# A change to a kernel

A Trainium2 kernel in raw Bass. Each change is traced through the code before it is run; then its result is given, and at the end why.

## The inputs

From the reference program:

~~~python
D_MODEL = 2048
BATCH = 1
SEQ = 512
DEPTH = 1
DEC_BATCH = 8
DEC_SEQ = 8
PAST_LEN = 4096
PAGE_SIZE = 128
HEAD_DIM = 128
N_Q_HEADS = 8
N_KV_HEADS = 2
ATTN_W = N_Q_HEADS * HEAD_DIM
KV_W = N_KV_HEADS * HEAD_DIM
LRU_W = D_MODEL // 2
N_LRU_BLOCKS = 8
LRU_BLOCK = LRU_W // N_LRU_BLOCKS
CONV_W = 4
LRU_C = 8.0
MIX_W = ATTN_W + LRU_W
IN_W = ATTN_W + 2 * KV_W + 2 * LRU_W
D_FF = 4 * D_MODEL
WINDOW = 128
ATTN_BLOCK = WINDOW
N_BUCKETS = 32
MAX_DISTANCE = 128
N_META = 16
EPS = 1e-6
kernel_name = "hymba_griffin_swa_sink_hybrid_step"
_drawn_inputs = setup_inputs
def setup_inputs(seed: int = 0) -> dict:
    key = jax.random.key(seed)
    ks = jax.random.split(key, 32)
    f32 = jnp.float32
    def nrm(k, shape, scale):
        return jax.random.normal(k, shape, f32) * scale
    kv_buf = min(WINDOW, PAST_LEN)
    u = jax.random.uniform(ks[15], (DEPTH, LRU_W), f32, 0.9, 0.999)
    a0 = u ** (1.0 / LRU_C)
    lru_lambda = jnp.log(a0) - jnp.log1p(-a0)
    return {
        "x_prompt": nrm(ks[0], (BATCH, SEQ, D_MODEL), 1.0),
        "x_sample": nrm(ks[1], (DEC_BATCH, DEC_SEQ, D_MODEL), 1.0),
        "cache_k_win": nrm(ks[2], (DEPTH, DEC_BATCH, kv_buf, N_KV_HEADS, HEAD_DIM), 1.0),
        "cache_v_win": nrm(ks[3], (DEPTH, DEC_BATCH, kv_buf, N_KV_HEADS, HEAD_DIM), 1.0),
        "state_conv": nrm(ks[4], (DEPTH, DEC_BATCH, CONV_W - 1, LRU_W), 1.0),
        "state_lru": nrm(ks[5], (DEPTH, DEC_BATCH, LRU_W), 0.5),
        "meta_tokens": nrm(ks[6], (N_META, D_MODEL), 1.0),
        "norm_mix_g": 1.0 + nrm(ks[7], (DEPTH, D_MODEL), 0.02),
        "w_in": nrm(ks[8], (DEPTH, D_MODEL, IN_W), D_MODEL ** -0.5),
        "conv_w": nrm(ks[9], (DEPTH, CONV_W, LRU_W), CONV_W ** -0.5),
        "conv_b": nrm(ks[10], (DEPTH, LRU_W), 0.01),
        "w_gate_a": nrm(ks[11], (DEPTH, N_LRU_BLOCKS, LRU_BLOCK, LRU_BLOCK), LRU_BLOCK ** -0.5),
        "b_gate_a": nrm(ks[12], (DEPTH, LRU_W), 0.01),
        "w_gate_x": nrm(ks[13], (DEPTH, N_LRU_BLOCKS, LRU_BLOCK, LRU_BLOCK), LRU_BLOCK ** -0.5),
        "b_gate_x": nrm(ks[14], (DEPTH, LRU_W), 0.01),
        "lru_lambda": lru_lambda,
        "attn_sinks": nrm(ks[16], (DEPTH, N_Q_HEADS), 1.0),
        "rel_bias": nrm(ks[17], (N_BUCKETS, N_Q_HEADS), 0.5),
        "attn_out_g": 1.0 + nrm(ks[18], (DEPTH, ATTN_W), 0.02),
        "rec_out_g": 1.0 + nrm(ks[19], (DEPTH, LRU_W), 0.02),
        "w_out": nrm(ks[20], (DEPTH, MIX_W, D_MODEL), MIX_W ** -0.5),
        "norm_mlp_g": 1.0 + nrm(ks[21], (DEPTH, D_MODEL), 0.02),
        "w_up": nrm(ks[22], (DEPTH, D_MODEL, D_FF), D_MODEL ** -0.5),
        "w_down": nrm(ks[23], (DEPTH, D_FF, D_MODEL), D_FF ** -0.5),
        "final_norm_g": 1.0 + nrm(ks[24], (D_MODEL,), 0.02),
    }
def setup_inputs(seed=0):
    import zlib
    import numpy as np
    out = dict(_drawn_inputs(seed))
    spreads = {}
    factors = {'b_gate_a': 24.069,
     'b_gate_x': 8.0,
     'attn_sinks': 8.0,
     'attn_out_g': 72.186,
     'rec_out_g': 68.452,
     'norm_mlp_g': 13.315,
     'final_norm_g': 22.616}
    for name, (base, spread) in spreads.items():
        noise = np.random.default_rng([zlib.crc32(name.encode()), seed]).standard_normal(out[name].shape)
        drawn = base * np.exp(spread * noise) if base else spread * noise
        out[name] = __import__('jax').numpy.asarray(drawn.astype(out[name].dtype))
    for name, factor in factors.items():
        out[name] = (out[name] * factor).astype(out[name].dtype)
    return out
~~~

## The kernel

This version passes the check below. Parts that the changes do not touch are left out, as marked.

~~~python
from contextlib import ExitStack
import numpy as np
import concourse.bass as bass
from concourse import mybir
F32 = mybir.dt.float32
F32R = mybir.dt.float32r
ALU = mybir.AluOpType
ACT = mybir.ActivationFunctionType
AX = mybir.AxisListType
P = 128
D_MODEL = 2048
SEQ = 512
# ... lines 13 to 32 left out
KT = D_MODEL // P
# ... lines 34 to 39 left out
SLAB_K = 8
SLAB = SLAB_K * P
RING = 4
RAW = 2
SLABS_REC = 2 * NB * 2
SLABS_QKV = (HEADS + 2 * KV) * 2
SLABS_IN = SLABS_REC + SLABS_QKV
SLABS_OUT = KT * 2
S_OUT = SLABS_IN
# ... lines 49 to 58 left out
_COLS = [("g_mix", KT), ("conv_w", CONV_W * NB), ("conv_b", NB), ("b_a", NB), ("b_x", NB), ("lam", NB),
# ... lines 60 to 137 left out
def hymba_layer(nc, weights, x_t, params, consts, rel_bias, onehot, gy_mask, w_gates, cache_kt, cache_v,
# ... lines 139 to 152 left out
        return nc.alloc_sbuf_tensor_at(name, [P] + shape, dt, offset=offset)
    def small(name, shape, dt=F32):
        return sb(name, shape, dt, region(4 * int(np.prod(shape))))
    QUAD = 2 * 7 * HW * 4
    CB = CW * 4
    quads_at = region(QSLOTS * QUAD)
    stage_at = region(4 * CB)
    sums_at = region(CB)
    blocks_at = region(6 * SLAB * 4)
    t2_at = region(SLAB * 4)
    pairs_at = region(3 * 2 * SLAB * 4)
    reg_a = quads_at
    reg_low = reg_a + 2 * KT * TILE
    reg_x = quads_at + 5 * QUAD
    reg_h = quads_at + (QSLOTS - 1) * QUAD
    xact = sb("xact", [2, 2, KT // 2, T], F32R, reg_a)
    def act_tile(lo, k):
        return xact[:, k // 8, lo, k % 8, :]
    ring_at = blocks_at + 3 * SLAB * 4
    w_raw = sb("w_raw", [RAW, SLAB], F32, ring_at)
    ring_at += RAW * SLAB * 4
    w_hi = [sb(f"w_hi{i}", [SLAB_K, P], F32R, ring_at + SLAB * 4 * o) for i, o in enumerate((2, 1, 5, 6))]
    w_lo = [sb(f"w_lo{i}", [SLAB_K, P], F32R, ring_at + SLAB * 4 * o) for i, o in enumerate((3, 4, 0, 7))]
    par = small("par", [NPAR])
    con = small("con", [2, P])
# ... lines 178 to 183 stand in the diff
    quad_in = sb("quad_in", [2, 4, HW], F32, stage_at + CB)
    diff = sb("diff", [4, HW], F32, stage_at + 3 * CB)
    diff_b = sb("diff_b", [4, HW], F32, quads_at + 5 * QUAD)
    late = sb("late", [2, 6, HW], F32, stage_at + CB)
    part = sb("part", [4, HW], F32, sums_at)
    blk = sb("blk", [6, SLAB], F32, blocks_at)
    w_t2 = sb("w_t2", [SLAB], F32, t2_at)
    w_pair = sb("w_pair", [3, 2, SLAB_K, P], F32R, pairs_at)
    ramp = sb("ramp", [3, 4, HW], F32, quads_at + 6 * QUAD)
    fin = sb("fin", [3, 4, HW], F32, quads_at + 3 * QUAD)
    fin_b = sb("fin_b", [3, 4, HW], F32, quads_at + 4 * QUAD)
    fin_sq = sb("fin_sq", [4, HW], F32, stage_at + 2 * CB)
    fin_acc = sb("fin_acc", [4, HW], F32, stage_at + 3 * CB)
    fin_diag = sb("fin_diag", [2, HW], F32, quads_at + 5 * QUAD)
    fin_sum = sb("fin_sum", [2, HW], F32, quads_at + 5 * QUAD + 4 * HW * 4)
    fin_last = sb("fin_last", [4, HW], F32, quads_at + 5 * QUAD + 6 * HW * 4)
    fin_rb = sb("fin_rb", [2, HW], F32, quads_at + 5 * QUAD + 2 * HW * 4)
    def home(v):
        b = HOME[v]
        if b < 2:
            return stage[:, b, :, :]
        if b < 5:
            return ramp[:, b - 2, :, :]
        return fin[:, b - 5, :, :] if b < 8 else fin_b[:, b - 8, :, :]
    top[0] = reg_low
    gate_w = small("gate_w", [2, P])
    conv_out = small("conv_out", [NB, 9, HIST])
    lru_out = small("lru_out", [NB, 1 + DEC_B])
    stat = small("stat", [3, 6, GQ])
    mlp_b = small("mlp_b", [T])
    assert top[0] <= reg_x
    top[0] = reg_x + KT * TILE
    acc = small("acc", [T])
    sq = small("sq", [2, T])
    sp2 = small("sp2", [NB])
    spt = small("spt", [4, NB])
    half_b = small("half_b", [2, NB])
    mlp_a = small("mlp_a", [T])
# ... lines 222 to 260 left out
    raw_landed = [sem(f"raw_landed{i}") for i in range(RAW)]
# ... lines 262 to 271 left out
    lo_ready = sem("lo_ready")
# ... lines 273 to 278 left out
    x_added = sem("x_added")
# ... lines 280 to 282 left out
    diag_ready = sem("diag_ready")
# ... lines 284 to 319 left out
    h_half = sem("h_half")
# ... lines 321 to 360 left out
    def col(name, i=0, n=1):
        a = COL[name][0]
        return par[:, a + i:a + i + n]
# ... lines 364 to 367 left out
    def live(buf, k=None):
        return halves(buf[:, META:T] if k is None else buf[:, k, META:T])
# ... lines 370 to 381 left out
    def h_tile(m):
        return h_f[:, bass.ds(m * TA, TA)] if not isinstance(m, int) else h_res[:, m, :]
# ... lines 384 to 418 left out
    def _(sp):
        def raw_load(i, slot, wait):
            if wait:
                sp.wait_ge(hi_ready, i * RAW + (slot - 1))
                sp.wait_ge(lo_ready, i * RAW + (slot - 1))
            sp.dma_start(w_raw[:, slot, :], weights_v[i, slot]).then_inc(raw_landed[slot], 16)
        weights_v = weights.rearrange("(i j) p n -> i j p n", j=RAW)
# ... lines 426 to 444 left out
        with sp.Fori(2, SLABS // RAW) as i:
            for j in range(RAW):
                raw_load(i, j, True)
        def w_load(v, b):
# ... lines 449 to 454 left out
            elif g == 3:
                sp.wait_ge(hi_ready, SLABS)
                sp.wait_ge(lo_ready, SLABS)
# ... lines 458 to 567 left out
    def _(pe):
        def products(slot, k, buf, kk, first, last, meta=False):
            c0, width = (0, HALF) if meta else (META, HA)
            wh, wl = w_hi[slot][:, k, :], w_lo[slot][:, k, :]
            banks = buf if isinstance(buf, tuple) else (2 * buf, 2 * buf + 1)
# ... lines 573 to 578 left out
        def slab(s, slot, buf, k0, first, last, ready=None, meta=False, head=()):
            pe.wait_ge(hi_ready, s + 1)
            pe.wait_ge(lo_ready, s + 1)
            for k in range(SLAB_K):
                if ready is not None:
                    ready(k)
                ins = products(slot, k, buf, k0 + k, first and k == 0, last and k == SLAB_K - 1, meta)
                if k in head:
                    ins.then_inc(rec_head, 1)
            ins.then_inc(slab_used, 1)
        def group(g, s, slot, buf, meta=False):
            pe.wait_ge(group_out, g - 1)
            slab(s, slot, buf, 0, True, False, meta=meta)
            slab(s + 1, slot + 1, buf, 8, False, True, meta=meta)
# ... lines 593 to 598 left out
        def spread(n, width=TA, bank=5):
            pe.wait_ge(diag_ready, n + 1)
# ... lines 601 to 609 left out
        def gates(n):
            pe.wait_ge(conv_ready, n + 1)
            pe.wait_ge(gate_landed, (n + 1) * 16)
            banks = (0, 1, 6, 7) if isinstance(n, int) and n == 0 else (4, 5, 6, 7)
# ... lines 614 to 618 left out
        def x_sums():
            pe.wait_ge(con_landed, 16)
            pe.wait_ge(x_added, KT - 1)
            token_sums(acc, cols=NORM_X)
        def x_spread():
            pe.wait_ge(diag_ready, 1)
# ... lines 625 to 627 left out
        for k in range(KT):
# ... lines 629 to 633 left out
            for b in range(2):
                s = k // SLAB_K * 2 + b
                if k % SLAB_K == 0:
                    pe.wait_ge(hi_ready, s + 1)
                    pe.wait_ge(lo_ready, s + 1)
# ... lines 639 to 642 left out
                ins = products(s, k % SLAB_K, b, k, k == 0, k == KT - 1, b == 0)
                if k % SLAB_K == SLAB_K - 1:
                    ins.then_inc(slab_used, 1)
        def gates_within(k):
            if k == SLAB_K - 2:
                gates(0)
        slab(4, 0, AHEAD // 2, 0, True, False, ready=gates_within, meta=True)
        slab(5, 1, AHEAD // 2, 8, False, True, meta=True)
# ... lines 651 to 661 left out
        slab(s0, 0, 0, 0, True, False)
# ... lines 663 to 677 left out
        slab(s0 + 1, 1, 0, 8, False, True)
        pe.wait_ge(group_out, g0)
        slab(s0 + 2, 2, 1, 0, True, False)
        pe.wait_ge(v_copied, 3)
        spread(1)
        slab(s0 + 3, 3, 1, 8, False, True)
# ... lines 684 to 740 left out
        def rec_slab(k):
            if k == 0:
                pe.wait_ge(hi_ready, S_OUT + 1)
                pe.wait_ge(lo_ready, S_OUT + 1)
            rec_ready_k(k)
            ins = products(0, k, SPARE, 8 + k, k == 0, k == SLAB_K - 1)
            if k == SLAB_K - 1:
                ins.then_inc(slab_used, 1)
        group(G_OUT - 2, SLABS_IN - 4, 0, 0)
        pe.wait_ge(rb_ready, 2)
        scores(0)
        pe.wait_ge(group_out, G_OUT - 2)
        slab(SLABS_IN - 2, 2, 1, 0, True, False)
        scores(1)
        slab(SLABS_IN - 1, 3, 1, 8, False, True)
        scores(2)
        pe.wait_ge(group_out, G_OUT - 1)
        for u in range(NU):
            turned(u)
            if u == 0:
                pe.wait_ge(group_out, G_OUT)
            if u + 3 == NU_PROMPT:
                pe.wait_ge(qs_ready, KV)
                pe.wait_ge(cache_landed, 32)
            if u + 3 < NU:
                scores(u + 3)
            for k in {NU_PROMPT - 1: (0, 1), NU_PROMPT: (2, 3), NU_PROMPT + 1: (4, 5), NU - 2: (6,), NU - 1: (7,)}.get(u, ()):
                rec_slab(k)
            weighted(u)
# ... lines 770 to 787 stand in the diff
                if b % 2:
                    pe.wait_ge(group_out, j * 2 + (G_OUT + b // 2))
                else:
                    pe.wait_ge(h_half, j * 2 + b // 2)
                slab(j * 4 + S_OUT + b, b, b % 2, 8 - 8 * (b % 2), True, True)
        for i in range(SLABS_OUT - 2 * TURN, SLABS_OUT):
            m = i - (SLABS_OUT - 2 * TURN) + KT - TURN
            if m == KT - TURN:
                pe.wait_ge(h_half, m)
            elif m < KT + 2:
                pe.wait_ge(group_out, G_OUT + m - 1)
            else:
                pe.wait_ge(h_ready, m - 5)
            slab(S_OUT + i, i % RING, i % 2, 0 if i < SLABS_OUT - TURN else 8, True, True,
                 head=HEADS_REC if i == SLABS_OUT - 1 else ())
        def bank_free(v, i):
            if v == 0:
                if i < 4:
                    pe.wait_ge(h_ready, KT - 1 + i // 2)
            elif v >= UP and i in SEEDED:
                pe.wait_ge(seeded, 4 * (v - UP) + SEEDED.index(i) + 1)
            elif i == 0:
                pe.wait_ge(s1_ready, v)
            elif i == 2:
                pe.wait_ge(p4_ready, v)
            else:
                at = {1: 1, 3: 2, 4: 4, 5: 5, 6: 7}[i]
                pe.wait_ge(evac, EV[v - 1] + at)
        def product(v, i, quads, opens, closes):
            wh, wl = w_half(v, i, 0), w_half(v, i, 1)
            sow = not (v >= UP and i in SEEDED)
            for j in quads:
                k, slot = j - window(v)[0], quad_at(v, j)
                for step, (w, lo) in enumerate(((wh, 0), (wh, 1), (wl, 0))):
                    ins = nc.tensor.matmul(ps[:, i, 0:HW], w[:, k, :], quad[:, slot, lo, X_OPERAND[i], :],
# ... lines 823 to 851 left out
        def unit(v):
# ... lines 853 to 857 left out
            for i in range(7):
# ... lines 859 to 865 left out
                if v == 1 and i == 0:
                    pe.wait_ge(diag_ready, 4)
# ... lines 868 to 890 left out
        for half in (1, 0):
            pe.wait_ge(diag_ready, 6 - half)
# ... lines 893 to 895 left out
    def _(act):
        def w_high(s, slot, free=True):
            act.wait_ge(raw_landed[slot % RAW], s * 8 + (16 - 8 * (slot % RAW)))
            if free:
                act.wait_ge(slab_used, s - (RING - 1))
            nc.scalar.activation(w_hi[slot][:, :, :], w_raw[:, slot % RAW, :].rearrange("p (k n) -> p k n", k=SLAB_K),
# ... lines 902 to 908 left out
        def x_high(k):
            nc.scalar.activation(act_tile(0, k)[:, :], x_raw[:, k, :], ACT.Copy, scale=col("g_mix", k))\
                .then_inc(xhi_ready, 1)
        def square_x(k):
            if k >= 3:
                act.wait_ge(x_added, k - 2)
# ... lines 915 to 939 left out
        def square_rec(n):
            act.wait_ge(rec_ready, n + 1)
            if not isinstance(n, int):
                act.wait_ge(rec_added, n)
            nc.scalar.activation(sq[:, 0, META:T], live_at(rec_f, n), ACT.Square).then_inc(rec_squared, 1)
        def gelu_square(n):
            act.wait_ge(group_out, n * 2 + 2)
            nc.scalar.activation(gel_t[:, :], gel[:, :], ACT.Square, scale=GELU_K).then_inc(g_squared, 1)
        def gelu_tanh(n):
            act.wait_ge(g_poly, n + 1)
            nc.scalar.activation(gel_t[:, :], gel_t[:, :], ACT.Tanh, scale=GELU_C).then_inc(g_tanh, 1)
        def gates(n):
            act.wait_ge(gates_ready, n + 1)
            a_ps, x_ps = ps[:, 4:6, 0:LH], ps[:, 6:8, 0:LH]
            if isinstance(n, int):
                act.wait_ge(sp_ready, 1)
                a_ps = ps[:, 0:2, 0:LH]
            nc.scalar.activation(t_a[:, :].rearrange("p (h n) -> p h n", h=2), a_ps, ACT.Tanh,
                                 bias=half_b[:, 0, bass.ds(n, 1)], scale=0.5).then_inc(tanh_a, 1)
            nc.scalar.activation(t_x[:, :].rearrange("p (h n) -> p h n", h=2), x_ps, ACT.Tanh,
                                 bias=half_b[:, 1, bass.ds(n, 1)], scale=0.5).then_inc(tanh_x, 1)
            act.wait_ge(tanh_a, n + 1)
            nc.scalar.activation(t_a[:, :], t_a[:, :], ACT.Tanh, bias=sp2[:, bass.ds(n, 1)],
                                 scale=sp2[:, bass.ds(n, 1)]).then_inc(tau_ready, 1)
        def gates_root(n):
            act.wait_ge(tau_ready, n + 1)
            nc.scalar.activation(t_s[:, :], t_a[:, :], ACT.Sqrt).then_inc(sqrt_ready, 1)
        def rec_block(n):
# ... lines 968 to 980 stand in the diff
        rec_block(0)
        with act.Fori(1, NB) as n:
            rec_block(n)
        def sample_bias(n):
            own, i, b, g = n % 2, n // 2 % 2, n // 4 % 4, n // 16
            src = g * GQ * GYR * GY + P - 1
            if own:
                c, width, src = P + DEC_T * (4 * i + b), DEC_T, src + P
            else:
                c, width = 0, P
            act.dma_start(bias_s[32 * b:32 * b + 32, i, g, c:c + width],
                          bass.AP(gy_dram, src, [[GYR * GY, GQ], [GY - 1, DEC_T], [1, width]])).then_inc(bias_landed, 16)
        for i in range(2, 8):
            w_high(SLABS_REC + 4 + i, i % RING)
            if i == 2:
                act.wait_ge(xr_kept, NB)
                act.dma_start(conv_o, conv_out[:, :, :, :]).then_inc(stored, 16)
                act.wait_ge(rec_ready, NB)
                act.dma_start(lru_o, lru_out[:, :, :]).then_inc(stored, 16)
                act.wait_ge(gy_stored, 16)
                for r in range(0, P, GYR):
                    act.dma_start(bias_p[r:r + GYR, :, :],
                                  bass.AP(gy_dram, P - 1 - r, [[GY - 1, GYR], [GYR * GY, HEADS], [1, 2 * P]])).then_inc(bias_landed, 16)
            if i >= 3:
                act.wait_ge(pads_ready, 1)
# ... lines 1006 to 1092 left out
        for k in range(HEADS):
            nc.scalar.activation(act_tile(0, k)[:, META:T], q[:, k, META:T], ACT.Copy, scale=col("g_att", k)).then_inc(xhi_ready, 1)
        root(2)
        def square_h(m, slot):
            act.wait_ge(h_ready, m + 1)
            if isinstance(m, int) and m < 2:
                nc.scalar.activation(sq[:, m, META:T], h_tile(m), ACT.Square).then_inc(h_squared, 1)
            else:
                act.wait_ge(h_added, m - 1)
                nc.scalar.activation(sq[:, slot, META:T], h_tile(m), ACT.Square).then_inc(h_squared, 1)
        def store_h(j):
            act.wait_ge(e21_ready, j + 1)
            at = h_dram[j] if isinstance(j, int) else h_dram[bass.ds(j, 1)].rearrange("o p c -> (o p) c")
# ... lines 1106 to 1108 left out
        def gain_h(n):
# ... lines 1110 to 1112 left out
            nc.scalar.activation(quad_src(n)[:, 0:4:3, :], halves(h_tile(2 * n)), ACT.Copy,
                                 scale=col("g_mlp", 2 * n)).then_inc(u_ready, 1)
            nc.scalar.activation(quad_src(n)[:, 1:3, :], halves(h_tile(2 * n + 1)), ACT.Copy,
                                 scale=col("g_mlp", 2 * n + 1)).then_inc(u_ready, 1)
        def gain_late(n):
# ... lines 1118 to 1120 left out
            elif n == 6:
                act.wait_ge(h_half, KT)
# ... lines 1123 to 1126 left out
            nc.scalar.activation(dst[0], halves(h_tile(2 * n)), ACT.Copy, scale=col("g_mlp", 2 * n)).then_inc(u_ready, 1)
            nc.scalar.activation(dst[1], halves(h_tile(2 * n + 1)), ACT.Copy, scale=col("g_mlp", 2 * n + 1)).then_inc(u_ready, 1)
        def quad_high(n):
# ... lines 1130 to 1155 left out
            if EARLY <= n < DEPTH:
                nc.scalar.activation(quad[:, quad_slot(n), 0, 0, :], h_tile(2 * n)[:, 0:HW], ACT.Copy,
                                     scale=col("g_mlp", 2 * n))
                nc.scalar.activation(quad[:, quad_slot(n), 0, 1:3, :], halves(h_tile(2 * n + 1)), ACT.Copy,
                                     scale=col("g_mlp", 2 * n + 1)).then_inc(quad_hi, 1)
# ... lines 1161 to 1206 left out
        def unit(v):
# ... lines 1208 to 1214 left out
            if upper_formed(v) is not None:
# ... lines 1216 to 1223 left out
            if n is not None:
# ... lines 1225 to 1242 left out
        for b in range(3):
            w_high(S_OUT + 4 + b, b)
        square_h(0, 0)
        w_high(S_OUT + 7, 3)
# ... lines 1247 to 1251 left out
        with act.Fori(1, KT // 2 - TURN // 2) as j:
            for b in range(2):
                w_high(j * 4 + S_OUT + 4 + 2 * b, 2 * b)
                w_high(j * 4 + S_OUT + 5 + 2 * b, 2 * b + 1)
# ... lines 1256 to 1259 left out
        for i in range(SLABS_OUT - TURN, SLABS_OUT):
            w_high(S_OUT + i, i % RING)
# ... lines 1262 to 1309 left out
        def gain_fin(f):
# ... lines 1311 to 1313 left out
            nc.scalar.activation(home(v)[:, 0:4:3, :], home(v)[:, 0:4:3, :], ACT.Copy, scale=col("g_fin", 2 * p))\
                .then_inc(fin_scaled, 1)
            nc.scalar.activation(home(v)[:, 1:3, :], home(v)[:, 1:3, :], ACT.Copy, scale=col("g_fin", 2 * p + 1))\
# ... lines 1317 to 1324 left out
            nc.scalar.activation(fin_last[:, b, :], home(v)[:, b, :], ACT.Square).then_inc(fin_squared, 1)
        root(4, 6, nrm_b)
        gain_fin(6)
        for half in (1, 0):
            act.wait_ge(spread_ready, 9 - 2 * half)
            nc.scalar.activation(fin_rb[:, half, :], ps[:, FIN_BANKS[half][1], 0:HW], ACT.Copy).then_inc(fin_rb_ready, 1)
    @block.gpsimd
    def _(pool):
        step = Steps(pool, pool_step)
        def w_low(s, slot, free=True):
            pool.wait_ge(raw_landed[slot % RAW], s * 8 + (16 - 8 * (slot % RAW)))
            pool.wait_ge(hi_ready, s + 1)
            if free:
                pool.wait_ge(slab_used, s - (RING - 1))
            nc.gpsimd.tensor_tensor(w_lo[slot][:, :, :], w_raw[:, slot % RAW, :].rearrange("p (k n) -> p k n", k=SLAB_K),
                                    w_hi[slot][:, :, :].bitcast(F32), ALU.subtract).then_inc(lo_ready, 1)
        g = nc.gpsimd
        def history(n):
            a = COL["hist"][0]
            nc.gpsimd.tensor_copy(sample(xp, S0)[:, :, 0:HIST],
                                  par[:, bass.ds(n * (DEC_B * HIST) + a, DEC_B * HIST)].rearrange(
                                      "p (b t) -> p b t", b=DEC_B)).then_inc(hist_ready, 1)
        pool.wait_ge(par_landed, 16)
        pool.wait_ge(x_squared, 2)
        pool.wait_ge(xlo_ready, 2)
        step(nc.gpsimd.memset(xp[:, 0:HIST], 0.0))
# ... lines 1351 to 1358 stand in the diff
            step(g.tensor_scalar(spt[:, 0, :], spt[:, 0, :], 1.0 / d, None, ALU.add))
        step(g.tensor_tensor(spt[:, 0, :], spt[:, 0, :], spt[:, 1, :], ALU.mult))
        step(g.tensor_scalar(spt[:, 0, :], spt[:, 0, :], 4.0, None, ALU.mult))
        g.tensor_tensor(sp2[:, :], spt[:, 0, :], spt[:, 2, :], ALU.add).then_inc(sp_ready, 1)
        def kept(n):
            pool.wait_ge(conv_ready, n + 1)
            nc.gpsimd.tensor_copy(conv_f[:, bass.ds(n * 9 * HIST, HIST)], xp[:, TP:TP + HIST]).then_inc(pool_step, 1)
            nc.gpsimd.tensor_copy(conv_f[:, bass.ds(n * 9 * HIST + HIST, DEC_B * HIST)].rearrange("p (b t) -> p b t", b=DEC_B),
                                  sample(xp, S0)[:, :, DEC_T:SEQ_S]).then_inc(xr_kept, 1)
            pool.wait_ge(xr_kept, n + 1)
        def add_rec(n, first):
            pool.wait_ge(rec_squared, n + 1)
            if first:
                pool.wait_ge(sums_ready, 1)
                nc.gpsimd.tensor_copy(acc[:, META:T], sq[:, 0, META:T]).then_inc(rec_added, 1)
            else:
                pool.wait_ge(rec_added, n)
                nc.gpsimd.tensor_tensor(acc[:, META:T], acc[:, META:T], sq[:, 0, META:T], ALU.add).then_inc(rec_added, 1)
# ... lines 1377 to 1391 stand in the diff
                pool.memset(bias_s[:, :, :, :], MASKED).then_inc(pads_ready, 1)
        with pool.Fori(SLABS_REC // 4 + KV, SLABS_IN // 4) as j:
            for i in range(4):
                w_low(j * 4 + 4 + i, i)
        pool.wait_ge(group_out, G_OUT)
        for g in range(KV):
            nc.gpsimd.tensor_copy(
                q_s[:, g, :].rearrange("p (b h t) -> p b h t", b=DEC_B, h=GQ),
                q[:, g * GQ:(g + 1) * GQ, TP:T].rearrange("p h (b t) -> p b h t", b=DEC_B)).then_inc(qs_ready, 1)
        step.loop(pool_base + NB)
        pool.wait_ge(sums_ready, 2)
        for u in range(NU):
            if u < NB:
                pool.wait_ge(xhi_ready, KT + u + 1)
                nc.gpsimd.tensor_tensor(act_tile(1, 8 + u)[:, META:T], rec[:, u, META:T], act_tile(0, 8 + u)[:, META:T].bitcast(F32),
                                        ALU.subtract).then_inc(rec_lo_ready, 1)
            kind, i, g = UNITS[u]
            pool.wait_ge(o_copied, u + 1)
            if kind == "prompt":
                c0, n = META + i * P, P
            else:
                c0, n = TP + 32 * i, 32
            o = q[:, g * GQ:(g + 1) * GQ, c0:c0 + n]
            s = sq[:, 0, 0:GQ * n].rearrange("p (h n) -> p h n", h=GQ)
            step(nc.gpsimd.tensor_tensor(s, o, o, ALU.mult))
# ... lines 1417 to 1423 left out
        def add_h(m, slot):
            pool.wait_ge(h_squared, m + 1)
            if isinstance(m, int) and m == 0:
                pool.wait_ge(sums_ready, 3)
                nc.gpsimd.tensor_copy(acc[:, META:T], sq[:, 0, META:T]).then_inc(h_added, 1)
            else:
                pool.wait_ge(h_added, m)
                nc.gpsimd.tensor_tensor(acc[:, META:T], acc[:, META:T], sq[:, slot, META:T], ALU.add).then_inc(h_added, 1)
        for b in range(3):
            w_low(S_OUT + 4 + b, b)
        add_h(0, 0)
        w_low(S_OUT + 7, 3)
        add_h(1, 1)
        with pool.Fori(1, KT // 2 - TURN // 2) as j:
            for b in range(2):
                w_low(j * 4 + S_OUT + 4 + 2 * b, 2 * b)
                w_low(j * 4 + S_OUT + 5 + 2 * b, 2 * b + 1)
                add_h(j * 2 + b, b)
        for i in range(SLABS_OUT - TURN, SLABS_OUT):
            w_low(S_OUT + i, i % RING)
# ... lines 1444 to 1451 left out
    def _(dve):
        step = Steps(dve, dve_step)
        v = nc.vector
        def diagonals(n, features, cols=NORM_ALL, bank=7, at=nrm, dst=diag, meanwhile=None):
# ... lines 1456 to 1462 left out
            if meanwhile is not None:
# ... lines 1464 to 1472 left out
            v.tensor_tensor(dst[:, 0:full].rearrange("p (b n) -> p b n", n=P),
                            ident.rearrange("p (o n) -> p o n", o=1).to_broadcast([P, nb - 1, P]),
                            r[:, 0:nb - 1].rearrange("p (b o) -> p b o", o=1).to_broadcast([P, nb - 1, P]),
                            ALU.mult).then_inc(diag_ready, 1)
        def spread_out(n, dst, cols=NORM_ALL, bank=5):
            c0, width = cols
            dve.wait_ge(spread_ready, n + 1)
            if width > BANK:
                step(v.tensor_copy(dst[:, c0 + BANK:c0 + width], ps[:, bank + 1, 0:width - BANK]))
            w = min(width, BANK)
            v.tensor_copy(dst[:, c0:c0 + w], ps[:, bank, 0:w]).then_inc(rb_ready, 1)
            dve.wait_ge(rb_ready, n + 1)
        def rsqrt(n, features, dst, cols=NORM_ALL):
            diagonals(n, features, cols)
            spread_out(n, dst, cols)
        dve.wait_ge(par_landed, 16)
        step(v.tensor_scalar(spt[:, 2, :], col("lam", 0, NB), -1.0, None, ALU.mult))
        v.tensor_tensor(spt[:, 0, :], col("lam", 0, NB), spt[:, 2, :], ALU.min).then_inc(sp_exp, 1)
        v.tensor_scalar(half_b[:, 0, :], col("b_a", 0, NB), 0.5, None, ALU.mult).then_inc(dve_step, 1)
        v.tensor_scalar(half_b[:, 1, :], col("b_x", 0, NB), 0.5, None, ALU.mult).then_inc(dve_step, 1)
        step.k += 2
        dve.wait_ge(sp_exp, 2)
        step(v.tensor_scalar(spt[:, 3, :], spt[:, 1, :], 2.0, None, ALU.add))
        step(v.reciprocal(spt[:, 3, :], spt[:, 3, :]))
        step(v.memset(spt[:, 0, :], 1.0 / 17.0))
# ... lines 1498 to 1507 stand in the diff
                                   ALU.mult, ALU.subtract).then_inc(xlo_ready, 1)
        def add_x(k):
            dve.wait_ge(x_squared, k + 1)
            if k >= 2:
                dve.wait_ge(x_added, k - 1)
            v.tensor_tensor(acc[:, :], acc[:, :], sq[:, k % 2, :], ALU.add).then_inc(x_added, 1)
        slab_low(0)
        x_low(0)
        slab_low(1)
        for k in range(1, KT):
            if k in (7, 8):
                slab_low(k - 5)
            if k < KT - 1:
                x_low(k)
                add_x(k)
        add_x(KT - 1)
        x_low(KT - 1)
        diagonals(0, D_MODEL, NORM_X, meanwhile=lambda: slab_low(4))
        dve.wait_ge(gy_ps_ready, 1)
        v.tensor_tensor(gy[0:HEADS, :], ps[0:HEADS, 6, 0:GY], gym[0:HEADS, :], ALU.add).then_inc(gy_ready, 1)
        dve.wait_ge(spread_ready, 1)
        step(v.tensor_copy(rb[:, BANK:T], ps[:, 6, GY:GY + T - BANK]))
        v.tensor_copy(rb[:, 0:BANK], ps[:, 7, 0:BANK]).then_inc(rb_ready, 1)
        dve.wait_ge(rb_ready, 1)
        STEPS_REC = 18
        first_base = step.k
        def rec_block(n):
            step.loop(n * STEPS_REC + first_base)
            dve.wait_ge(slab_used, n * 4 + 2)
            dve.wait_ge(hist_ready, n + 1)
            b = AHEAD if isinstance(n, int) and n == 1 else 0
            v.tensor_tensor(xp[:, HIST:HIST + HALF], ps[:, b, 0:HALF], rb[:, 0:HALF], ALU.mult).then_inc(dve_step, 1)
            v.tensor_tensor(xp[:, HIST + HALF:HIST + TP], ps[:, b + 1, 0:TP - HALF], rb[:, HALF:TP], ALU.mult)\
                .then_inc(dve_step, 1)
            step.k += 2
# ... lines 1543 to 1548 stand in the diff
                ins = v.scalar_tensor_tensor(xc[:, :], xp[:, j:j + LT], dcol("conv_w", n + j * NB), xc[:, :],
                                             ALU.mult, ALU.add)
                if j < CONV_W - 1:
                    step(ins)
# ... lines 1553 to 1560 stand in the diff
            step(v.tensor_scalar(t_r[:, :], t_a[:, :], 1.0, None, ALU.add))
            step(v.reciprocal(t_r[:, :], t_r[:, :]))
            dve.wait_ge(g_tanh, n + 1)
            step(v.scalar_tensor_tensor(gel[:, :], gel_t[:, :], 1.0, gel[:, :], ALU.add, ALU.mult))
            dve.wait_ge(sqrt_ready, n + 1)
            step(v.tensor_scalar(t_a[:, :], t_r[:, :], 2.0, -1.0, ALU.mult, ALU.add))
            step(v.tensor_tensor(t_s[:, :], t_s[:, :], t_r[:, :], ALU.mult))
            step(v.memset(t_s[:, 0:1], 0.5))
            step(v.tensor_tensor(t_s[:, :], t_s[:, :], t_x[:, :], ALU.mult))
            pads = [sample(t, TP)[:, :, 0:HIST] for t in (t_a, t_s)]
            step(v.memset(pads[0], 0.0))
            step(v.tensor_copy(pads[1], par[:, bass.ds(n * (DEC_B * HIST) + COL["h0"][0], DEC_B * HIST)].rearrange(
                "p (b t) -> p b t", b=DEC_B)))
            step(v.tensor_tensor_scan(hs[:, :], t_a[:, :], t_s[:, :], 0.0, ALU.mult, ALU.add))
            v.tensor_copy(lru_f[:, bass.ds(n * 9, 1)], hs[:, TP - 1:TP]).then_inc(dve_step, 1)
            v.tensor_copy(lru_f[:, bass.ds(n * 9 + 1, DEC_B)], sample(hs, TP)[:, :, SEQ_S - 1]).then_inc(dve_step, 1)
            v.scalar_tensor_tensor(rec_f[:, bass.ds(n * T + META, SEQ)], gel[:, 0:SEQ], 0.5, hs[:, META:TP],
                                   ALU.mult, ALU.mult).then_inc(dve_step, 1)
            v.scalar_tensor_tensor(
                rec_f[:, bass.ds(n * T + TP, TS)].rearrange("p (b t) -> p b t", b=DEC_B),
                gel[:, SEQ:TA].rearrange("p (b t) -> p b t", b=DEC_B), 0.5,
                sample(hs, TP)[:, :, HIST:SEQ_S], ALU.mult, ALU.mult).then_inc(rec_ready, 1)
            step.k += 3
            dve.wait_ge(rec_ready, n + 1)
            assert step.k == STEPS_REC, step.k
        dve.wait_ge(slab_used, 3)
# ... lines 1587 to 1616 left out
        def front(u):
# ... lines 1618 to 1626 left out
            if kind == "prompt":
                off = 2 * P - nk
                s_in = ps[:, b0:b0 + 2, :].rearrange("p c (h n) -> p (c h) n", h=2)[:, :, 0:nk]
                bias, sink = bias_p[:, g * GQ:(g + 1) * GQ, off:off + nk], col("sink_p", g * GQ, GQ)
                dst = probs[u % 3][:, :, 0:nk]
            else:
                s_in, bias, sink = ps[:, b0, 0:nk], bias_s[:, i, g, :], col("sink_s", g)
# ... lines 1634 to 1639 left out
            v.tensor_tensor(st[:, 2, hs_], sink, st[:, 0, hs_], ALU.subtract).then_inc(negmax_ready, 1)
# ... lines 1641 to 1663 left out
        for k in range(HEADS):
            dve.wait_ge(xhi_ready, KT + NB + k + 1)
            v.scalar_tensor_tensor(act_tile(1, k)[:, META:T], q[:, k, META:T], col("g_att", k), act_tile(0, k)[:, META:T].bitcast(F32),
                                   ALU.mult, ALU.subtract).then_inc(xlo_ready, 1)
        def add_scaled(i, buf, tile, done):
            dve.wait_ge(slab_used, i + (S_OUT + 1))
            part_sums = ps[:, SPARE[0]:SPARE[1] + 1:2, 0:HA] if buf is None else acc_pair(buf)
            v.tensor_tensor(halves(tile), halves(tile), part_sums, ALU.add).then_inc(done, 1)
        def add_half(i, buf, m, done):
            dve.wait_ge(slab_used, i + (S_OUT + 1))
            v.tensor_tensor(live(half_out), acc_pair(buf), live(rn_att), ALU.mult).then_inc(group_out, 1)
            dve.wait_ge(group_out, m + (G_OUT + 1))
            v.tensor_tensor(h_tile(m), h_tile(m), half_out[:, META:T], ALU.add).then_inc(done, 1)
        def base_sum(j):
            if not isinstance(j, int) or j > 0:
# ... lines 1679 to 1687 left out
        def quad_diff(n):
# ... lines 1689 to 1698 left out
            v.tensor_tensor(d[:, 0:2, :], a1122, a21.to_broadcast([P, 2, HW]), ALU.subtract).then_inc(diff_ready, 1)
            dve.wait_ge(diff_ready, diffs_before(n) + 1)
            v.scalar_tensor_tensor(d[:, 2, :], d[:, 1, :], -1.0, a11, ALU.mult, ALU.subtract).then_inc(diff_ready, 1)
            dve.wait_ge(diff_ready, diffs_before(n) + 2)
            v.scalar_tensor_tensor(d[:, 3, :], a12, -1.0, d[:, 2, :], ALU.mult, ALU.subtract).then_inc(diff_ready, 1)
        def quad_low(n):
# ... lines 1705 to 1707 left out
            if EARLY <= n < DEPTH:
                hi, lo = (quad[:, quad_slot(n), i] for i in range(2))
                v.scalar_tensor_tensor(lo[:, 0, :], h_tile(2 * n)[:, 0:HW], col("g_mlp", 2 * n), hi[:, 0, :].bitcast(F32),
                                       ALU.mult, ALU.subtract)
                v.scalar_tensor_tensor(lo[:, 1:3, :], halves(h_tile(2 * n + 1)), col("g_mlp", 2 * n + 1),
                                       hi[:, 1:3, :].bitcast(F32), ALU.mult, ALU.subtract).then_inc(quad_lo, 1)
                return
            v.tensor_tensor(quad[:, quad_slot(n), 1, 0:3, :], quad_src(n)[:, 0:3, :], quad[:, quad_slot(n), 0, 0:3, :].bitcast(F32), ALU.subtract)\
                .then_inc(quad_lo, 1)
        def diff_low(n):
            dve.wait_ge(diff_hi, n + 1)
            v.tensor_tensor(quad[:, quad_slot(n), 1, 3:7, :], diff_buf(n),
                            quad[:, quad_slot(n), 0, 3:7, :].bitcast(F32), ALU.subtract).then_inc(diff_lo, 1)
        def w_rest(u, i):
# ... lines 1722 to 1726 left out
            v.tensor_tensor(w_half(u, i, 1), w_operand(u, i), w_half(u, i, 0).bitcast(F32), ALU.subtract).then_inc(wl_ready, 1)
        def w_sum(u, k):
# ... lines 1729 to 1734 left out
            if waits is not None:
# ... lines 1736 to 1743 left out
        def hid_sums(j):
# ... lines 1745 to 1751 left out
            v.tensor_tensor(diff[:, 0:2, :], c[:, 0:3:2, :], c[:, 3:4, :].to_broadcast([P, 2, HW]), ALU.subtract)\
                .then_inc(s_summed, 1)
            dve.wait_ge(s_summed, 3 * k + 1)
            v.scalar_tensor_tensor(diff[:, 2, :], diff[:, 1, :], -1.0, c[:, 0, :], ALU.mult, ALU.subtract).then_inc(s_summed, 1)
            dve.wait_ge(s_summed, 3 * k + 2)
            v.scalar_tensor_tensor(diff[:, 3, :], c[:, 1, :], -1.0, diff[:, 2, :], ALU.mult, ALU.subtract).then_inc(s_summed, 1)
# ... lines 1758 to 1781 left out
        def evac_u3(u):
            dve.wait_ge(prod_done, 7 * u + 5)
            dve.wait_ge(evac, EV[u] + 2)
            v.scalar_tensor_tensor(part[:, 3, :], bank(4), -1.0, part[:, 2, :], ALU.mult, ALU.subtract).then_inc(evac, 1)
        def evac_c22(u):
            dve.wait_ge(p4_ready, u + 1)
            v.tensor_tensor(home(u)[:, 3, :], part[:, 1, :], bank(4), ALU.subtract).then_inc(evac, 1)
        def evac_c12(u):
            dve.wait_ge(prod_done, 7 * u + 6)
            dve.wait_ge(evac, EV[u] + 3)
            v.tensor_tensor(home(u)[:, 2, :], part[:, 3, :], bank(5), ALU.subtract).then_inc(evac, 1)
        def evac_c22_rest(u):
            dve.wait_ge(evac, EV[u] + 5)
            v.tensor_tensor(home(u)[:, 3, :], home(u)[:, 3, :], home(u)[:, 2, :], ALU.subtract).then_inc(evac, 1)
        def evac_c21(u):
            dve.wait_ge(prod_done, 7 * u + 7)
            v.tensor_tensor(home(u)[:, 1, :], part[:, 3, :], bank(6), ALU.subtract).then_inc(evac, 1)
        def unit(u):
# ... lines 1800 to 1805 left out
            if d is not None and d - DEPTH not in SUMMED:
# ... lines 1807 to 1809 left out
            if upper_formed(u) is not None:
# ... lines 1811 to 1814 left out
            if n is not None:
# ... lines 1816 to 1827 left out
            w_sum(u + 1, 0)
            if u == TILES2 - 1:
                fin_add(6)
                fin_fold()
            evac_c12(u)
            w_sum(u + 1, 1)
            w_rest(u + 1, 1)
            if EVACS[u] == 7:
                evac_c22_rest(u)
            evac_c21(u)
            w_sum(u + 1, 2)
            w_rest(u + 1, 2)
            if u == UP - 1:
                quad_low(DEPTH + 2)
            w_sum(u + 1, 3)
            if 2 * UP < u < 2 * UP + 6:
                fin_add(u - 2 * UP)
        def fin_add(f):
            dve.wait_ge(fin_squared, f + 1)
            if f > 1:
                dve.wait_ge(fin_added, f - 1)
            v.tensor_tensor(fin_acc[:, :, :], fin_acc[:, :, :], fin_sq[:, :, :], ALU.add).then_inc(fin_added, 1)
        def fin_fold():
            dve.wait_ge(fin_added, 6)
            v.tensor_tensor(fin_sum[:, :, :], fin_acc[:, 0:4:2, :], fin_acc[:, 1:4:2, :], ALU.add).then_inc(fin_summed, 1)
        dve.wait_ge(rec_lo_ready, NB)
# ... lines 1854 to 1861 stand in the diff
                dve.wait_ge(h_ready, 1)
            add_half(2 + b, b, b, h_ready)
        for i in range(1, 4):
            dve.wait_ge(h_landed[i], 16)
        def add_tile(m, i):
            dve.wait_ge(h_ready, m)
            add_scaled(i, 0, h_tile(m), h_half)
            dve.wait_ge(h_half, m + 1)
            add_half(i + 1, 1, m, h_ready)
        base_sum(0)
        quad_diff(0)
        quad_low(0)
        diff_low(0)
        with dve.Fori(1, KT // 2 - TURN // 2) as j:
            for b in range(2):
                add_tile(j * 2 + b, j * 4 + 2 * b)
            base_sum(j)
        quad_diff(1)
        first = SLABS_OUT - 2 * TURN
        def add_att(m):
            i = first + m - (KT - TURN)
            dve.wait_ge(h_half, m)
            add_half(i, i % 2, m, h_half)
        def add_rec(m):
            i = first + TURN + m - (KT - TURN)
            dve.wait_ge(h_half, KT)
            dve.wait_ge(h_ready, m)
            add_scaled(i, i % 2, h_tile(m), h_ready)
# ... lines 1890 to 1964 left out
        for half in (1, 0):
            k = 3 * (1 - half)
            v.tensor_tensor(fin_diag[:, half, 2 * P:HW], ident[:, P - rest:P], r[:, k + 2:k + 3].to_broadcast([P, rest]), ALU.mult)
            v.tensor_tensor(fin_diag[:, half, 0:2 * P].rearrange("p (b n) -> p b n", n=P),
                            ident.rearrange("p (o n) -> p o n", o=1).to_broadcast([P, 2, P]),
                            r[:, k:k + 2].rearrange("p (b o) -> p b o", o=1).to_broadcast([P, 2, P]),
                            ALU.mult).then_inc(diag_ready, 1)
        for half in (1, 0):
# ... lines 1973 to 1975 left out
            for f in range(3, 8):
# ... lines 1977 to 1983 left out
                for b in range(2):
                    k = 2 * half + b
                    ins = v.scalar_tensor_tensor(y[:, k, :], y[:, k, :], col("g_fin", 2 * (DEPTH - 2) + (0, 1, 1, 0)[k]),
# ... lines 1987 to 1999 left out
def kernel(x_prompt, x_sample, cache_k_win, cache_v_win, state_conv, state_lru, meta_tokens, norm_mix_g, w_in, conv_w,
# ... lines 2001 to 2047 left out
    parts = {"g_mix": per_channel(norm_mix_g), "conv_w": per_channel(A(conv_w)[0]), "conv_b": per_channel(conv_b),
             "b_a": per_channel(b_gate_a), "b_x": per_channel(b_gate_x), "lam": per_channel(lru_lambda),
# ... lines 2050 to 2093 left out
~~~

## The check

Each version is built for the chip and then run in the instruction-level simulator with its race detector on. The run must end, and the outputs must be finite and agree with the reference within bounds. A version can fail by a data race, a semaphore race, a deadlock, NaN or inf, wrong values, a read of memory that it has not written, or a refusal by the build. The simulator fills memory that was never written with NaN and refuses most reads of bytes that still belong to an earlier tile.

## Change 1, to the kernel above

~~~diff
--- before.py
+++ after.py
@@ -178,6 +178,7 @@
     rb = small("rb", [T])
     nrm = small("nrm", [4, 5])
     nrm_b = small("nrm_b", [4, 6])
+    lut = small("lut", [1])
     assert top[0] <= nc.sbuf_usable_end, top[0] - nc.sbuf_usable_end
     quad = sb("quad", [QSLOTS, 2, 7, HW], F32R, quads_at)
     stage = sb("stage", [2, 4, HW], F32, stage_at)
@@ -770,18 +771,17 @@
         def att_ready_k(k):
             pe.wait_ge(xhi_ready, KT + 8 + k + 1)
             pe.wait_ge(xlo_ready, KT + k + 1)
-        def att_and_spread(k):
-            if k == 5:
+        def late_spread(k):
+            if k == 1:
                 spread(2)
-            att_ready_k(k)
         pe.wait_ge(o_copied, NU)
         slab(S_OUT + 1, 1, 1, 8, True, True)
         pe.wait_ge(o_added, NU)
         token_sums(acc, bank=4)
         pe.wait_ge(pt_copied, NU)
-        slab(S_OUT + 2, 2, 0, 0, True, True, att_and_spread)
+        slab(S_OUT + 2, 2, 0, 0, True, True, att_ready_k)
         pe.wait_ge(h_half, 2)
-        slab(S_OUT + 3, 3, 1, 0, True, True)
+        slab(S_OUT + 3, 3, 1, 0, True, True, late_spread)
         pe.wait_ge(group_out, G_OUT + 1)
         with pe.Fori(1, KT // 2 - TURN // 2) as j:
             for b in range(4):
@@ -968,13 +968,17 @@
             def high(i):
                 w_high(n * 4 + i, i % RING)
             tap0(n)
-            high(6)
+            if isinstance(n, int):
+                high(6)
+            nc.scalar.activation(lut[:, :], col("lam", 0, 1), ACT.Tanh)
             gelu_square(n)
+            if not isinstance(n, int):
+                high(6)
             gates(n)
             act.dma_start(gate_w[:, :, :], w_gates[n + 1]).then_inc(gate_landed, 16)
             gelu_tanh(n)
+            high(7)
             gates_root(n)
-            high(7)
             high(8)
             high(9)
             square_rec(n)
@@ -1351,8 +1355,7 @@
         a = COL["hist"][0]
         nc.gpsimd.tensor_copy(sample(xp, S0)[:, :, 0:HIST],
                               par[:, a:a + DEC_B * HIST].rearrange("p (b t) -> p b t", b=DEC_B)).then_inc(hist_ready, 1)
-        pool.wait_ge(diag_ready, 1)
-        w_low(5, 1)
+        pool.wait_ge(x_added, KT - 6)
         pool.wait_ge(sp_atanh, 1)
         for d in (15, 13, 11, 9, 7, 5, 3, 1):
             step(g.tensor_tensor(spt[:, 0, :], spt[:, 0, :], spt[:, 3, :], ALU.mult))
@@ -1377,15 +1380,15 @@
         def rec_block(n, first):
             kept(n)
             history(n + 1)
-            for i in (6, 7, 8, 9):
-                w_low(n * 4 + i, i % RING)
+            pool.wait_ge(lo_ready, n * 4 + 7)
+            w_low(n * 4 + 7, 3)
             add_rec(n, first)
         step.loop(step.k)
         pool_base = step.base
         rec_block(0, True)
         with pool.Fori(1, NB) as n:
             rec_block(n, False)
-        for i in range(2, 8):
+        for i in range(8):
             w_low(SLABS_REC + 4 + i, i % RING)
             if i == 2:
                 pool.wait_ge(rec_ready, NB)
@@ -1498,10 +1501,11 @@
         step(v.tensor_scalar(spt[:, 2, :], spt[:, 2, :], 0.0, 2.0, ALU.max, ALU.mult))
         step(v.tensor_tensor(spt[:, 1, :], spt[:, 1, :], spt[:, 3, :], ALU.mult))
         v.tensor_tensor(spt[:, 3, :], spt[:, 1, :], spt[:, 1, :], ALU.mult).then_inc(sp_atanh, 1)
-        def slab_low(s):
+        def slab_low(s, slot=None):
+            slot = s % RING if slot is None else slot
             dve.wait_ge(hi_ready, s + 1)
-            v.tensor_tensor(w_lo[s % RING][:, :, :], w_raw[:, s % RAW, :].rearrange("p (k n) -> p k n", k=SLAB_K),
-                            w_hi[s % RING][:, :, :].bitcast(F32), ALU.subtract).then_inc(lo_ready, 1)
+            v.tensor_tensor(w_lo[slot][:, :, :], w_raw[:, slot % RAW, :].rearrange("p (k n) -> p k n", k=SLAB_K),
+                            w_hi[slot][:, :, :].bitcast(F32), ALU.subtract).then_inc(lo_ready, 1)
         def x_low(k):
             dve.wait_ge(xhi_ready, k + 1)
             v.scalar_tensor_tensor(act_tile(1, k)[:, :], x_raw[:, k, :], col("g_mix", k), act_tile(0, k)[:, :].bitcast(F32),
@@ -1543,6 +1547,11 @@
             v.tensor_tensor(sample(xp, S0)[:, :, HIST:SEQ_S],
                             ps[:, b + 1, TP - HALF:HALF].rearrange("p (b t) -> p b t", b=DEC_B),
                             rb[:, TP:T].rearrange("p (b t) -> p b t", b=DEC_B), ALU.mult).then_inc(group_out, 1)
+            if isinstance(n, int) and n == 0:
+                slab_low(5, 1)
+            else:
+                dve.wait_ge(lo_ready, n * 4 + 4)
+                slab_low(n * 4 + 4, 0)
             dve.wait_ge(group_out, n * 2 + 1)
             dve.wait_ge(tap0_ready, n + 1)
             for j in range(1, CONV_W):
@@ -1553,8 +1562,11 @@
             ins.then_inc(conv_ready, 1)
             dve.wait_ge(slab_used, n * 4 + 4)
             v.tensor_tensor(halves(gel[:, :]), acc_pair(1), live(rb), ALU.mult).then_inc(group_out, 1)
+            if not (isinstance(n, int) and n == 0):
+                slab_low(n * 4 + 5, 1)
             dve.wait_ge(g_squared, n + 1)
             v.scalar_tensor_tensor(gel_t[:, :], gel_t[:, :], 1.0, gel[:, :], ALU.add, ALU.mult).then_inc(g_poly, 1)
+            slab_low(n * 4 + 6, 2)
             dve.wait_ge(tanh_x, n + 1)
             step(v.scalar_tensor_tensor(t_x[:, :], t_x[:, :], 1.0, xc[:, :], ALU.add, ALU.mult))
             dve.wait_ge(tau_ready, n + 1)
@@ -1854,8 +1866,8 @@
         dve.wait_ge(h_landed[0], 16)
         add_scaled(0, None, h_tile(0), h_half)
         diagonals(2, LRU_W, NORM_ALL, bank=4)
+        add_scaled(1, 1, h_tile(1), h_half)
         spread_out(2, rn_att, NORM_ALL)
-        add_scaled(1, 1, h_tile(1), h_half)
         for b in range(2):
             dve.wait_ge(h_half, 2)
             if b == 1:
~~~

### Trace

1. The hunks in diff order.
   - SBUF: `lut`, a [P, 1] fp32 tensor, is allocated through `small`.
   - PE tail: `spread(2)` moves from slab `S_OUT + 2` (k == 5) to slab `S_OUT + 3` (k == 1).
   - ACT `rec_block`: a Tanh into `lut` is added. `high(6)` moves after `gelu_square` when n is a register, and `high(7)` moves before `gates_root`.
   - Pool preamble: the `diag_ready` wait and `w_low(5, 1)` go, and `x_added >= KT - 6` comes in.
   - Pool `rec_block`: four `w_low` become one, for slab 4n+7, behind `lo_ready >= 4n+7`. The later loop becomes `range(8)`.
   - DVE: `slab_low` gains a slot, and calls for slabs 5, 4n+4, 4n+5 and 4n+6 are added.
   - DVE tail: `add_scaled(1, ...)` moves between `diagonals(2)` and `spread_out(2)`.

2. `lut` is 4 bytes plus any rounding in `region`, so growth is small. The ACT instruction writes [P, 1] from `col("lam", 0, 1)`, SBUF to SBUF. `par` was landed before `x_high` used `g_mix` from it, and those precede `rec_block`. Successive writes to `lut` have no semaphore between them, but all are on ScalarE, whose queue is strict FIFO, and nobody reads it. Does the detector flag a same-engine write after write? The printed `quad_high` issues two writes with only the last incremented, but to different bytes, so it settles nothing. In each block `gates` waits for `conv_ready`, `gates_ready` and `tanh_a >= n + 1`; the last is an ACT completion later in program order than the `lut` write. In-order completion puts the earlier write before it. The next trip's write is therefore ordered.

3. Which slabs does each engine lower? Preamble DVE: 0, 1, then k=7 gives 2, k=8 gives 3, and `meanwhile` gives 4. Old Pool did 5, then block n did 4n+6..4n+9: n=0 gives 6..9, and n=7 gives 34..37. The later loop did SLABS_REC+4+i for i=2..7. With NB=8, SLABS_REC=32, so it did 38..43. New: DVE block 0 does 5 and 6, and Pool does 7. Block n≥1 does 4n+4, 4n+5, 4n+6 on DVE and 4n+7 on Pool. For n=1 these are 8, 9, 10, 11; for n=7, 32, 33, 34, 35. Pool then starts at 36 and continues to 43. The old set 5..43 is covered exactly once.

4. Is the `lo_ready` order kept across engines? Count s must precede slab s.
   - Slab 5: DVE is at 5 after its own slab 4, and waits only `hi_ready >= 6`.
   - Slab 6: DVE, after 5 in queue order. Slab 7: Pool waits `lo_ready >= 7`, meaning 0..6 are done.
   - Slab 8: DVE waits `lo_ready >= 8` for n=1. Slab 11: Pool waits 11.
   - Slab 36: Pool's own slab 35 incremented before it, and 32..34 were met by the wait of 35.
   The alternation is closed by waits at both handovers. Inside DVE's trio, increments fall in engine order.

5. Slots: ACT high(6) uses slot 2, 7 uses 3, 8 uses 0, 9 uses 1. DVE `slab_low(n*4+4, 0)`, `(n*4+5, 1)`, `(n*4+6, 2)` and Pool `(n*4+7, 3)` match s mod 4. Raw slot is slot % 2 and matches s mod 2.

6. Is `w_lo[slot]` free when DVE writes? `w_low` waited `slab_used >= s - 3`; `slab_low` waits only `hi_ready >= s + 1`. ACT `w_high` waits `slab_used >= s - 3` before writing `w_hi`, so its increment follows that wait, and `hi_ready` s+1 carries the release. The `free` flag could drop the wait for early slabs; slabs 4 and 5 lie in left-out lines. For slab 5 DVE has itself waited `slab_used >= 2` at block 0's head, exactly s-3. For 6, block 0's `slab_used >= 4` precedes it. Raw data: `hi_ready` follows `raw_landed` on ACT, and the next load to the raw slot waits `hi_ready` and `lo_ready`, so the raw slab is still there.

7. Is the sync raw load guarded? `raw_load(i, slot)` waits for both counters at 2i+slot-1. Slab s reuses the raw slot of s-2 and waits >= s-1, meaning slabs 0..s-2 are lowered. With step 4's order that holds.

8. Deadlock, block 0. Preamble ACT lines are left out; high 5 is produced before `rec_block`, since `high(6)` begins it. DVE block 0: `slab_used >= 2`, `hist_ready >= 1`, evacuation, then slab 5.
   - PE needs slab 4 for its first AHEAD slab, and slab 5 for the second. `ready=gates_within` puts `gates(0)` at k=6 of slab 4, awaiting `conv_ready >= 1`.
   - DVE then reaches conv, increments `conv_ready`, and waits `slab_used >= 4`. Where do increments 3 and 4 come from? The x loop runs s=0..3: at k=7 b=0,1 give 2, and at k=15 give 4. So `slab_used` is 4 before slab 4. No dependency on 5.
   - DVE slab 6 needs `hi_ready >= 7`. ACT `high(6)` needs `slab_used >= 3`, met; it follows `tap0(0)`, whose body is left out but preceded it before.
   - Pool 7 needs `hi_ready >= 8`: ACT `high(7)` follows `gelu_tanh(0)`, which needs `g_poly >= 1`. DVE gives `g_poly` before slab 6. It also needs `slab_used >= 4`, met, and its raw slot 1 needs slab 5 lowered, done early by DVE.

9. Deadlock, block n=1. DVE head: `slab_used >= 6`, slabs 4 and 5 consumed. It waits `lo_ready >= 8`: Pool slab 7, from Pool block 0. Pool does `kept(0)`, `history(1)` then slab 7, with nothing from DVE block 1. DVE then needs `hi_ready >= 9`: ACT `high(8)` in block 0 after `gates_root(0)`, needing `slab_used >= 5` and raw slab 8, which awaits `lo_ready >= 7`. All produced.
   - Slab 9 (DVE) needs `high(9)`, in ACT block 0: `slab_used >= 6`, raw awaiting `lo_ready >= 8`, met by Pool 7. It sits before `square_rec(0)`, and DVE block 0's `rec_ready` needs nothing of it.
   - DVE waits `slab_used >= 8` for the gelu half: slabs 6, 7 consumed, which need lo 6 and 7, given. PE's interleave of slab 8 or `gates(1)` is left out.
   - Slab 10 follows `g_poly` on DVE. ACT `high(10)` now follows `gelu_square(1)`, which waits `group_out >= 4`; DVE gives that beforehand. Raw 10 awaits `lo_ready >= 9`, given by DVE's slab 8. `high(10)` needs `slab_used >= 7`, implied by 8. ACT then goes on to `gates(1)`, while DVE awaits `tanh_x`.
   - `gates` for n≥1 uses banks 4..7 at PE, possibly between slabs 6..9; of those slabs DVE lowers 6, 8 and 9 before its `tanh_x` wait, and Pool lowers 7 in its block 0. Slab 9's hi comes in ACT block 0. Thus no cycle.

10. Last trip n=7: ACT does high 34..37. DVE lowers 32, 33, 34, Pool 35, then 36 and 37 by Pool with `slab_used >= 33` and 34. DVE after the loop waits `slab_used` 3+... in left-out code. Pool's 36 needs only hi and PE. Before reaching i == 2, Pool holds no new wait on DVE's later work, except `add_rec(7)` needing `rec_squared`; ACT issues `square_rec` after high(37). Raw 37 awaits `lo_ready >= 36`, which Pool 35 gives before `add_rec`. Raw 38 awaits 37, from Pool 36. The order closes.

11. Pool preamble: the removed `diag_ready` wait also ordered any write behind `x_added`; the next line waits `sp_atanh`. `spt` inputs are DVE's before `sp_atanh`; `lo_ready` no longer incremented by Pool there. `x_added >= 10` is met by DVE `add_x` with no Pool dependency. `xp` memset is guarded by the earlier `x_squared` and `xlo_ready` waits. Does `xp` or `acc` alias need the diagonals? Pool's `memset(xp)` preceded the wait already. `add_rec` writes `acc` behind `sums_ready >= 1`, untouched.

12. `STEPS_REC` stays 18: `slab_low` never touches `step.k`. `g_poly`'s write and `slab_low(6)` between it and `t_x` raise no hazard. Step waits lag by values, unchanged.

13. PE tail: `spread(2)` waits `diag_ready >= 3` and writes banks 5 and 6 by default. Old order: inside slab `S_OUT + 2`. Now slab `S_OUT + 3` uses buf 1, banks 2 and 3, disjoint. But `h_half >= 2` comes before it at PE: it needs DVE `add_scaled(1)`, and old DVE had that after `spread_out(2)`, so the DVE move is required and is made. Now DVE: `add_scaled(0)`, `diagonals(2)` needing token sums in bank 4, `add_scaled(1)` needing `slab_used >= S_OUT + 2` (slab S_OUT+1), then `spread_out` waits `spread_ready >= 3`. Token sums precede slab S_OUT+2 at PE. `h_half` reaches 2, then PE issues the spread. No cycle. Is slab S_OUT+3's own supply independent? ACT and Pool lowered 35..., and S_OUT+3 needs hi/lo earlier than `square_h`. Fine.
   - `add_half(2)` reads `rn_att`, written by `spread_out`, whose `rb_ready` wait precedes it.
   - SPARE banks are read by `add_scaled(0)` before `diagonals(2)`, so before `diag_ready` 3 and the spread's overwrite.
   - Bank 2/3: slab S_OUT+3 opens after `h_half >= 2`, which follows the read. Closed.

14. `xact` ready for slab S_OUT+3 comes from slab S_OUT+2's `att_ready_k`, waited earlier at PE.

15. Forecast: the counts, handovers and moved waits all close. The riskiest new access is DVE's write of `w_lo[slot]` with no `slab_used` wait, closed by `act.wait_ge(slab_used, s - (RING - 1))` ahead of the `hi_ready` increment. A pass is expected, with left-out PE and ACT lines as the residual risk.

Verdict before the run: it passes the check (chance of passing: 80 in 100).

### Result

The version passed the check. It also gave the right result on a Trainium2 chip.

## Why change 1 passed

A near version failed with a semaphore race:

~~~text
SemaphoreRace: DVE (I-19695) increments semaphore 122:lo_ready from 8 to 9 and is not ordered after SP (I-23965)'s wait for it >= 8, which can be met by Pool (I-19126) (incremented it to 8) and also by this update: on hardware the wait may pass after either.
~~~

From that version to this one:

~~~diff
--- before.py
+++ after.py
@@ -1551,4 +1551,5 @@
                 slab_low(5, 1)
             else:
+                dve.wait_ge(lo_ready, n * 4 + 4)
                 slab_low(n * 4 + 4, 0)
             dve.wait_ge(group_out, n * 2 + 1)
@@ -1866,6 +1867,6 @@
         add_scaled(0, None, h_tile(0), h_half)
         diagonals(2, LRU_W, NORM_ALL, bank=4)
+        add_scaled(1, 1, h_tile(1), h_half)
         spread_out(2, rn_att, NORM_ALL)
-        add_scaled(1, 1, h_tile(1), h_half)
         for b in range(2):
             dve.wait_ge(h_half, 2)
~~~

The most fragile place is the shared counter `lo_ready`, which in the recurrent blocks passes from Pool to DVE and back. The waits compare only a count, so slab s must be increment s + 1 whichever engine does it. Pool lowers slab 7 and takes the count from 7 to 8; DVE lowers slab 8 and takes it from 8 to 9.

DVE's `hi_ready >= 9` does not order it after Pool. The raw load of slab 8 needs only `lo_ready >= 7`, so ACT can finish the high half of slab 8 while Pool still works on slab 7. `dve.wait_ge(lo_ready, n * 4 + 4)`, 8 at n = 1, closes this. On the way back, Pool's `pool.wait_ge(lo_ready, n * 4 + 7)` does the same.

The near version lacks the DVE wait, and the message names its `lo_ready` update from 8 to 9 against SP's wait for >= 8. By the formula in `raw_load`, that wait (i = 4, slot 1) guards the load of slab 9 into `w_raw` slot 1, which Pool may still be reading for slab 7. An early DVE increment could release it.

The deciding rule comes from the message and the repair: an update that could also meet a wait must be ordered after that wait or, as the added DVE wait does here, after the update that is meant to meet it.

The trace in hindsight. The forecast was right, and step 4 decided it: DVE waits `lo_ready >= 8` at n = 1, and "The alternation is closed by waits at both handovers". Step 7 ties that order to the reuse of the raw slots. Step 15 ranks the `w_lo` write as riskiest, while the near run broke at the counter.

Step 2 is false in "`gates` waits for `conv_ready`, `gates_ready` and `tanh_a >= n + 1`". ACT's `gates` waits `gates_ready`, `sp_ready` for an integer n, and `tanh_a`; the `conv_ready` wait is in PE's `gates`.

Steps 8 and 9 rested on left-out PE and ACT lines, and step 13 on the unprinted `spread` body and `SPARE`. The pass settles these doubts for the simulator, and the chip run gave the right result.

To carry over. When work that increments one shared semaphore is split between engines, check at every handover that the next engine waits for the previous engine's last count, or that its increment is ordered after every wait that it could also meet. A wait on another counter, here `hi_ready`, may be reachable before that increment.
